# A change to a kernel

A Trainium2 kernel in raw Bass. Each change is traced through the code before it is run; then its result is given, and at the end why.

## The inputs

From the reference program:

~~~python
D_MODEL = 1024
BATCH = 1
SEQ = 1024
DEPTH = 1
LRU_WIDTH = 5 * D_MODEL // 4
LRU_BLOCKS = 16
LRU_BLOCK = LRU_WIDTH // LRU_BLOCKS
CONV_WIDTH = 4
LRU_C = 8.0
RW_HEAD = 64
RW_WIDTH = D_MODEL
RW_HEADS = RW_WIDTH // RW_HEAD
RW_DECAY_LORA = 64
RW_AAA_LORA = 64
RW_MV_LORA = 32
RW_GATE_LORA = 160
RW_LN_EPS = 64e-5
ATT_HEAD = 64
ATT_HEADS = D_MODEL // ATT_HEAD
ATT_KV_HEADS = ATT_HEADS // 4
ATT_GROUP = ATT_HEADS // ATT_KV_HEADS
ATT_WIDTH = ATT_HEADS * ATT_HEAD
KV_WIDTH = ATT_KV_HEADS * ATT_HEAD
WINDOW = 128
BLOCK = 128
D_FF = -(-8 * D_MODEL // (3 * 256)) * 256
N_BRANCH = 3
RMS_EPS = 1e-6
QK_EPS = 1e-6
NEG_INF = -1e30
RW_SIZES = (RW_WIDTH, RW_WIDTH, RW_WIDTH, RW_DECAY_LORA, RW_AAA_LORA, RW_GATE_LORA)
RW_COLS = sum(RW_SIZES)
RW_POINTS = tuple(int(v) for v in np.cumsum(RW_SIZES)[:-1])
IN_SIZES = (LRU_WIDTH, LRU_WIDTH, RW_COLS, ATT_WIDTH, KV_WIDTH, KV_WIDTH, N_BRANCH * D_MODEL)
IN_COLS = sum(IN_SIZES)
~~~

The reference program's inputs, by name, type and shape:

~~~text
x: float32 [1, 1024, 1024]
c: float32 [1, 1024]
w_ada: float32 [1, 1024, 6144]
b_ada: float32 [1, 6144]
w_in: float32 [1, 1024, 10528]
conv_w: float32 [1, 4, 1280]
conv_b: float32 [1, 1280]
lru_wa: float32 [1, 16, 80, 80]
lru_ba: float32 [1, 1280]
lru_wx: float32 [1, 16, 80, 80]
lru_bx: float32 [1, 1280]
lru_lambda: float32 [1, 1280]
w_lru_o: float32 [1, 1280, 1024]
rw_mu: float32 [1, 3360]
rw_w0: float32 [1, 1024]
rw_w2: float32 [1, 64, 1024]
rw_a0: float32 [1, 1024]
rw_a2: float32 [1, 64, 1024]
rw_g2: float32 [1, 160, 1024]
rw_kk: float32 [1, 1024]
rw_ka: float32 [1, 1024]
rw_rk: float32 [1, 1024]
rw_ln_w: float32 [1, 1024]
rw_ln_b: float32 [1, 1024]
rw_v0: float32 [0, 1024]
rw_v1: float32 [0, 1024, 32]
rw_v2: float32 [0, 32, 1024]
w_rw_o: float32 [1, 1024, 1024]
q_gain: float32 [1, 64]
k_gain: float32 [1, 64]
sinks: float32 [1, 16]
w_att_o: float32 [1, 1024, 1024]
w_out: float32 [1, 1024, 1024]
w_ffn_in: float32 [1, 1024, 5632]
w_ffn_out: float32 [1, 2816, 1024]
~~~

## The kernel

This version passes the check below. Parts that the changes do not touch are left out, as marked.

~~~python
import math
from contextlib import ExitStack
import numpy as np
import concourse.bass as bass
from concourse import mybir
F32 = mybir.dt.float32
F32R = mybir.dt.float32r
I32 = mybir.dt.int32
ALU = mybir.AluOpType
ACT = mybir.ActivationFunctionType
AX = mybir.AxisListType
P = 128
T = 1024
D = 1024
KT = D // P
LRU_W, LRU_BLK = 1280, 80
# ... lines 17 to 20 left out
KV_HEADS, HEAD = 4, 64
FF = 2816
FF_GROUP = 2
CHUNK = 64
# ... lines 25 to 32 left out
COL_K = COL_Q + 1024
# ... lines 34 to 54 left out
def constants():
# ... lines 56 to 69 left out
    for lv in range(LEVELS):
        s = 2 ** lv
        at = C_LV + 2 * lv * CHUNK
# ... lines 73 to 75 left out
def gate_pieces(j):
    got = []
    for b in range(LRU_G * P // LRU_BLK):
        b0, b1 = b * LRU_BLK, (b + 1) * LRU_BLK
# ... lines 80 to 87 left out
class Block:
    def __init__(self, name, c, i=0):
        at = BASE[name] + c
        self.slot = at % 2
        self.before = i * PER[name] + at
        self.loads = i * (PER[name] // 2) + at // 2 - STREAM_START // 2
def build(nc, a, out):
    ctx = ExitStack()
    with ctx:
# ... lines 97 to 103 left out
        x_hi = sb("x_hi", [P, KT, T], F32R)
        x_lo = sb("x_lo", [P, KT, T], F32R)
# ... lines 106 to 117 left out
        ps = ctx.enter_context(nc.psum_tensor("ps", [P, 8, 512], F32))
        ident = keep[:, C_ID:C_ID + P]
        headsum = keep[:, C_BD:C_BD + P]
        ones = keep[:, C_ONE:C_ONE + P]
        def carve(sizes):
            at, got = 0, {}
# ... lines 124 to 142 left out
        def made_by(engine, *names):
            got = [sem(n) for n in names]
            engine_sems[engine] += got
            return got if len(got) > 1 else got[0]
# ... lines 147 to 162 left out
        def upto(n):
            return max(n, 0) + 1 if isinstance(n, int) else n + 1
# ... lines 165 to 167 left out
        def load_block(sp, blk, src, width):
# ... lines 169 to 172 left out
            sp.dma_start(dst, src).then_inc(s_w[blk.slot], 16)
        def split_block(pool, blk, n):
            raw, hi, lo = (t[:, blk.slot, 0:n] for t in (w_raw, w_hi, w_lo))
            pool.wait_ge(s_w[blk.slot], blk.loads * 16 + 16)
            pool.wait_ge(s_dense, upto(blk.before - 1))
            wait_alone(pool)
            nc.gpsimd.tensor_copy(hi, raw).then_inc(s_whi, 1)
            pool.wait_ge(s_whi, upto(blk.before + 1))
            nc.gpsimd.tensor_tensor(lo, raw, hi.bitcast(F32), ALU.subtract).then_inc(s_wsplit, 1)
# ... lines 182 to 188 left out
        def dense(pe, blk, width=P, tiles=KT, first=0, ready=None, after=None, used=None):
            pe.wait_ge(s_wsplit, upto(blk.before + 1))
            dst = [ps[0:width, 2 * blk.slot + h, :] for h in range(2)]
            for k in range(tiles):
                if ready is not None:
                    made, before, steps = ready
                    pe.wait_ge(made, upto(before + (k + 1) * steps))
                w = [t[:, blk.slot, k * width:(k + 1) * width] for t in (w_hi, w_lo)]
                x = [[t[:, (first + k) % KT, h * 512:(h + 1) * 512] for h in range(2)] for t in (x_hi, x_lo)]
                ins = three_passes(dst, w, x, k == 0, k == tiles - 1)
                if k == tiles - 1:
                    ins.then_inc(s_dense, 1)
                elif used is not None:
                    ins.then_inc(used, 1)
                if after is not None:
                    after(k)
# ... lines 205 to 221 left out
        def load_parameters(act):
            for src, dst in (("rw_w0", PR_W0), ("rw_a0", PR_A0), ("rw_kk", PR_KK), ("rw_ka", PR_KA), ("rw_rk", PR_RK),
                             ("rw_ln_w", PR_LNW), ("rw_ln_b", PR_LNB)):
                act.dma_start(row_rw[dst:dst + 8, :], a[src][0].rearrange("(t p) -> t p", p=P)).then_inc(s_par, 16)
# ... lines 226 to 229 left out
            for src, dst in (("conv_b", LP_CB), ("lru_ba", LP_BA), ("lru_bx", LP_BX), ("lru_lambda", LP_LAM)):
                act.dma_start(row_lru[dst:dst + LRU_T, :], a[src][0].rearrange("(t p) -> t p", p=P)).then_inc(s_par, 16)
# ... lines 232 to 243 left out
        al, rt = rw["ar"][:, 0:T], rw["ar"][:, T:2 * T]
        chunked = lambda ap: ap.rearrange("p (c n) -> p c n", c=CHUNKS)
        ar = rw["ar"].rearrange("p (s c n) -> p c s n", s=2, c=CHUNKS)
# ... lines 247 to 252 stand in the diff
        y1 = chunked(rw["y1"])
        gt, qq, ffm, SS = chunked(rt), chunked(rw["bn"]), chunked(rw["kt"]), chunked(al)
        HEADS = (slice(0, 64), slice(64, 128))
        def batch(B):
            return slice(B * BATCH, (B + 1) * BATCH)
        def blocks_of(ap, lv, odd):
            return ap.rearrange("p c (b two e) -> p c b two e", two=2, e=2 ** lv)[..., odd, :]
        def bank(B, n, rows=slice(0, P)):
# ... lines 261 to 267 left out
        mask_ready = made_by("dve", "masks_ready")
        (r_lwa, r_kks, r_g, r_bon, r_yt) = made_by("pe", "rw_lora_done", "rw_kk_sums", "rw_g_done", "rw_bonus_sums", "rw_y_transposed")
        (r_tk, r_am, r_x0, r_y1, r_xu, r_ak, r_w, r_qmg, r_s, r_y) = made_by(
            "pe", "tokens_major_done", "pair_products_done", "level0_product_done", "level_product_done", "level_update_done", "ak_v_done",
            "solve_done", "q_m_and_g_done", "state_done", "y_batch_done")
        (a_xp, a_sa, a_sqk, a_gate, a_g, a_exp, a_f, a_wa) = made_by(
            "act", "rw_stream_copied", "rw_sigmoids_ready", "rw_kk_squared", "gate_ready", "rw_g_ready",
            "rw_exponentials", "rw_state_scale", "rw_lora_in_ready")
        (a_tk, a_y1, a_ak, a_yt, a_ysq, a_yr) = made_by(
            "act", "tokens_major_first_half", "level_product_ready", "ak_v_ready", "y_first_chunks",
            "y_squared", "y_root")
        x_id = made_by("pool", "inverse_started")
        (v_mix, v_kn, v_c, v_fin, v_tk, v_am, v_x0, v_xu, v_w, v_qmg, v_s, v_post, v_zero) = made_by(
            "dve", "rw_stream_mixed", "rw_kk_scale_ready", "rw_prep", "rw_bonus_ready", "tokens_major_second_half", "pair_products_ready", "level0_ready",
            "level_ready", "solve_ready", "q_m_and_g_ready", "state_ready", "rw_post", "rw_zeroed")
# ... lines 283 to 293 left out
        ADA_PHASE = 4
        ADA_G = (LRU_G - 1) * ADA_PHASE
        ADA_U = ADA_G // KT
# ... lines 297 to 303 left out
        GROUPS = KV_HEADS
        UNITS = 8
        ALL = GROUPS * UNITS
# ... lines 307 to 320 left out
        squares = at_["sq"].rearrange("p (s n) -> p s n", s=2)
        BANK_O, BANK_X, BANK_D, BANK_S, BANK_P = 0, 1, 2, 4, 6
        FILL = 8
        s_am, s_kfirst = sem("attention_masks_loaded"), sem("k_half_loaded")
        t_half, t_ns, t_vt, t_kt, t_sc, t_pt, t_o = made_by(
            "pe", "projection_half_done", "norm_sums_done", "kv_transposed", "k_transposed_back", "scores_done", "probs_transposed", "attention_out_done")
        t_cp, t_sq, t_rt, t_v, t_e, t_ptc, t_oc, t_k2 = made_by(
            "act", "projection_copied", "head_squares", "head_root", "kv_ready", "exp_done", "probs_t_ready", "attention_out_ready", "k_ready")
        t_rc, t_n, t_d, t_p, t_z, t_dc = made_by("dve", "head_rsqrt", "k_normed", "softmax_steps", "probs_ready", "att_zeroed", "denominator_steps")
        mg = carve([("x2", KT * T), ("mix", KT * T), ("gt", 2 * T), ("t", 2 * T), ("pad", 1536), ("yraw", 2 * T), ("more", T)])
# ... lines 331 to 333 left out
        yraw = [mg["yraw"][:, 0:T], mg["yraw"][:, T:2 * T], mg["more"]]
        Y_SLOTS = len(yraw)
# ... lines 336 to 339 left out
        s_y = [sem(f"y_tile_loaded_{k}") for k in range(Y_SLOTS)]
        s_g = [sem("gate_tile_loaded_0"), sem("gate_tile_loaded_1")]
        s_x2, s_out = sem("x_loaded_again"), sem("out_stored")
# ... lines 343 to 348 stand in the diff
              ("oc0", 4, "w_att_o", 0, y_c, 2), ("oc1", 4, "w_att_o", 512, y_c, 2),
# ... lines 350 to 355 stand in the diff
        LAST_BANK = [2 * ((m + 2) % 4) for m in range(8)]
        FIRST_WITH_X, X_BLOCKS, X_LOADS = 3, (1, 5), (0, 4)
        Y_BLOCKS = ((1, 2, 3), (0, 1, 2, 5))
        Y_TICKS = {ALL - UNITS - 3: (0, 1), ALL - UNITS - 2: (2, 3)}
# ... lines 360 to 362 left out
        for nm, *_ in BR:
            EV0[nm] = _n if nm != "oa0" else -EARLY
            _n = EV0[nm] + 8 * M_EV[nm]
        EV_ALL = _n
        def first_step(n):
            nm = BR[n // 8][0]
            return EV0[nm] + n % 8 * M_EV[nm] + 1
        lam_s = made_by("dve", "lambda_steps")
# ... lines 371 to 394 left out
        def _(sp):
# ... lines 396 to 401 left out
            for part, (n0, n1) in enumerate(ADA_PARTS):
                for n in range(n0, n1):
                    if n >= ADA_SLOTS:
                        sp.wait_ge(ada_acc, upto(n - ADA_SLOTS + 1))
                    src = w_ada[n // 2 * P:(n // 2 + 1) * P, n % 2 * 1024:(n % 2 + 1) * 1024]
                    sp.dma_start(ada_w0[:, n % ADA_SLOTS, :], src).then_inc(s_ada[part], 16)
# ... lines 408 to 423 left out
            def load_gate_weights(g, j):
                for nm, q in (("lru_wa", 0), ("lru_wx", 1)):
                    for b, side, r0, r1, br, o0, o1, bo in PIECES_OF[j]:
                        src = a[nm][0, bass.ds(g * 8 + b, 1), br:br + r1 - r0, bo:bo + o1 - o0].rearrange("o n m -> (o n) m")
                        sp.dma_start(gw[r0:r1, j, q, abs(side), o0:o1], src).then_inc(s_gw[j], 16)
            with sp.Fori(0, TURNS["lru"]) as g:
                for c, (kind, j) in enumerate(LRU_ORDER):
# ... lines 431 to 440 left out
                    if c in (4, 6, 8, 9):
                        first = ADA_PHASE * (4, 6, 8, 9).index(c)
                        for n in range(first, first + ADA_PHASE):
                            sp.wait_ge(ada_acc, upto(g * ADA_G + (ADA_ACC0 + n - 1)))
                            wait_alone(sp)
                            src = w_ada[n % KT * P:(n % KT + 1) * P, bass.ds(g * (ADA_U * 1024) + 1024 * (2 + n // KT), 1024)]
                            sp.dma_start(ada_w1[:, n % 2, :], src).then_inc(s_adb[n % 2], 16)
            for gg in range(GROUPS):
# ... lines 449 to 451 left out
                for s in range(2):
                    src = cols(w_in, COL_K + 256 * s + HEAD * gg, HEAD)
                    sp.dma_start(dst[:, :, s, :], src).then_inc(s_w[b.slot] if s else s_kfirst, 16)
# ... lines 455 to 459 left out
                    sp.dma_start(at_["mask"], a["consts"][:, C_ATT:C_ATT + 512]).then_inc(s_am, 16)
            def load_y(g, part):
                if g < len(BR):
# ... lines 463 to 469 stand in the diff
                    sp.wait_ge(t_oc, upto(ALL))
# ... lines 471 to 477 stand in the diff
                    for t in range(2):
# ... lines 479 to 484 stand in the diff
                    if g >= FIRST_WITH_X and m in X_LOADS:
                        load_x(2 * (g - FIRST_WITH_X) + X_LOADS.index(m))
            for half in range(2):
                wv = a["w_out"][0][half * 512:(half + 1) * 512, :]
                with sp.Fori(0, 4) as i:
                    for c in range(2):
                        load_block(sp, Block(f"wout{half}", c, i), cols(wv, c * P + i * 2 * P, P), P)
# ... lines 492 to 497 left out
            for part in range(2):
                load_up(Block("ffn_first", part), 0, part)
# ... lines 500 to 516 left out
        def _(pool):
            seed(pool, "pool")
            def split_turns(name, sizes):
                with pool.Fori(0, TURNS[name]) as i:
                    for c, n in enumerate(sizes):
                        split_block(pool, Block(name, c, i), n)
            for c, n in enumerate((1024, 1024, 256)):
                split_block(pool, Block("lora", c), n)
            with pool.Fori(0, PAIRS) as i:
                for c in range(6):
                    split_block(pool, Block("rwkv", c, i), 1024)
# ... lines 528 to 531 left out
                        nc.gpsimd.tensor_copy(rw["xx"].rearrange("p (c n) -> p c n", n=CHUNK), eye.unsqueeze(1).broadcast_to([P, 2 * CHUNKS, CHUNK])).then_inc(x_id, 1)
            split_turns("lru", [1024] * (2 * LRU_G))
            for c in range(PER["att"]):
# ... lines 535 to 541 stand in the diff
            for c in range(2):
                split_block(pool, Block("ffn_first", c), 1024)
            split_turns("ffn", [1024] * 6)
            for c in range(4):
                split_block(pool, Block("ffn_last", c), 1024)
        @blockctx.tensor
        def _(pe):
            mm = nc.tensor.matmul
# ... lines 550 to 556 left out
            for k, row in enumerate((row_rw, row_lru)):
# ... lines 558 to 565 left out
            for part, (c0, c1) in enumerate(ADA_COLS):
                half = c0 // 8
                pe.wait_ge(ada_acc, upto(ADA0 - 1 + half))
# ... lines 569 to 593 left out
            with pe.Fori(0, PAIRS) as i:
# ... lines 595 to 607 left out
                def key_squares(k):
# ... lines 609 to 618 left out
                    if k in (4, 5):
                        h = k - 4
                        hs = slice(h * 512, (h + 1) * 512)
                        mm(ps[:, 6 + h, :], rw["lg0"], rw["g0"][:, hs], start=True, stop=False)
                        ins = mm(ps[:, 6 + h, :], rw["lg1"][0:32, :], rw["g1"][0:32, hs], start=False, stop=True)
# ... lines 624 to 626 left out
                dense(pe, Block("rwkv", 3, i), after=key_squares)
                pe.wait_ge(a_xp, upto(XP0 + i * 3 + 3))
                dense(pe, Block("rwkv", 4, i))
                pe.wait_ge(v_kn, upto(i * 2 + 1))
                pe.wait_ge(v_c, upto(i * VC + PREP.index("rk") + 1))
                sums(4, headsum, rw["y1"]).then_inc(r_bon, 1)
# ... lines 633 to 635 left out
                each = [[(c, h, hp) for c in range(B * BATCH, (B + 1) * BATCH) for h, hp in enumerate(HEADS)] for B in range(2)]
                for B in range(2):
# ... lines 638 to 640 left out
                    for j in range(4 * B, 4 * B + 4):
                        tok = slice(j * P, (j + 1) * P)
                        for q, src in enumerate((rw["v"], rw["bn"], rw["kt"], al)):
# ... lines 644 to 651 stand in the diff
                            for hp in HEADS:
                                dst = ps[hp, c // 2, c % 2 * 256 + at:c % 2 * 256 + at + 2 * CHUNK]
                                ins = mm(dst, src[hp, c * CHUNK:(c + 1) * CHUNK], ar[hp, c, :, :], start=True, stop=True)
                        if c % 4 == 3:
                            ins.then_inc(r_am, 1)
                for B in range(2):
                    pe.wait_ge(v_am, upto(i * 6 + 3 * B + 2))
                    wait_alone(pe)
                    for c, h, hp in each[B]:
                        ins = mm(bank(B, 1, hp)[:, c % BATCH, :], am[hp, c, AM_KA, :], tk[hp, c, TK_V, :], start=True, stop=True)
# ... lines 662 to 664 left out
                    for c, h, hp in each[B]:
                        ins = mm(bank(B, 0, hp)[:, c % BATCH, :], am[hp, c, AM_BA, :], ident[hp, hp], start=True, stop=True)
# ... lines 667 to 785 left out
            def project(gg, first, last):
                for step in range(first, last):
# ... lines 788 to 797 left out
                    x = [[t[:, k, h * 512:(h + 1) * 512]] for t in (x_hi, x_lo)]
# ... lines 799 to 801 left out
            def kv_to_tokens(gg, hb):
# ... lines 803 to 805 left out
                elif gg == 0:
# ... lines 807 to 809 left out
                for b in range(4):
                    ins = pe.transpose(ps[:, BANK_X, b * P:(b + 1) * P], at_["kvt"][:, (4 * hb + b) * P:(4 * hb + b + 1) * P], ident)
                ins.then_inc(t_vt, 1)
            def k_back(gg, hb):
                pe.wait_ge(t_n, upto(3 * gg + 3))
                if hb == 0:
                    pe.wait_ge(t_v, upto(2 * gg + 2))
                else:
                    pe.wait_ge(t_k2, upto(2 * gg + 1))
# ... lines 819 to 832 stand in the diff
                pe.wait_ge(t_cp, upto(2 * (3 * gg + t + 1) + 2))
                if U == 0:
                    pe.wait_ge(t_z, upto(5))
# ... lines 836 to 838 left out
                for nn in range(2):
                    n = n0 + nn
                    for h, hp in enumerate(HEADS):
                        ins = mm(ps[:, BANK_S + h, nn * 256:(nn + 1) * 256], aq[gg % 2][hp, t, n * P:(n + 1) * P], ak[hp, gg % 2, n * P:n * P + 256], start=True, stop=True)
                ins.then_inc(t_sc, 1)
            def turn_probs(U):
# ... lines 845 to 848 left out
                for h in range(2):
                    for nn in range(2):
                        for kb in range(2):
                            at = (2 * nn + kb) * P
                            ins = pe.transpose(ps[:, BANK_P + h, at:at + P], asc[:, U % 3, h, nn, kb * P:(kb + 1) * P], ident)
                ins.then_inc(t_pt, 1)
            def weigh_values(U):
# ... lines 856 to 858 left out
                for nn in range(2):
                    for kb in range(2):
                        for h, hp in enumerate(HEADS):
                            at = h * 512 + (2 * nn + kb) * P
                            ins = mm(ps[hp, BANK_O, nn * P:(nn + 1) * P], akv[:, gg % 3, n0 + nn + kb, HEAD:P], apt[:, U % 2, at:at + P], start=kb == 0, stop=kb == 1)
                ins.then_inc(t_o, 1)
            pe.wait_ge(ada_out, upto(TURNS["lru"] * ADA_U + ADA_OUT0))
            def branch_part(step):
                m, h, k = step // 8, step // 4 % 2, step % 4
                blk = Block("oa0", m % 2, m // 2)
# ... lines 869 to 875 stand in the diff
                if k == 3:
                    ins.then_inc(s_dense if h else t_half, 1)
            project(0, 0, 16)
            kv_to_tokens(0, 0)
            project(0, 16, 20)
            kv_to_tokens(0, 1)
            project(0, 20, 34)
            k_back(0, 0)
# ... lines 884 to 890 stand in the diff
                early = 4 * j if nx == GROUPS else None
                if tick < ALL:
                    scores(tick)
                if fill is not None:
                    project(nx, fill, fill + 3)
# ... lines 896 to 898 left out
                if nx < GROUPS and j in (1, 2):
                    kv_to_tokens(nx, j - 1)
                if nx < GROUPS and j in (4, 5):
# ... lines 902 to 907 stand in the diff
                    branch_part(early + 2)
                if 0 <= tick - 3 < ALL:
                    weigh_values(tick - 3)
                if fill is not None:
                    project(nx, fill + 6, fill + 8)
# ... lines 913 to 919 stand in the diff
            def x_tokens(t):
                pe.wait_ge(s_x2, 16 * (t + 1))
                if t >= 2:
# ... lines 923 to 926 left out
            for g, (nm, kts, *_) in enumerate(BR):
                for m in range(8):
                    n = g * 8 + m
                    if n < EARLY:
# ... lines 931 to 937 stand in the diff
                first = (HALF * (len(BR) % 2) + HALF * half) % KT
                for i in range(4):
                    for c in range(2):
                        if half == 0 and i == 0:
# ... lines 942 to 948 stand in the diff
                    ins = mm(ps[:, 4, b:b + 1], x2_acc[:, b * P:(b + 1) * P], ones[:, 0:1], start=True, stop=True)
                ins.then_inc(m_ss, 1)
            def token_factors():
                for b in range(8):
                    pe.wait_ge(m_n, upto(KT + 1 + b))
                    ins = mm(ps[:, 6 + b // 4, b % 4 * P:(b % 4 + 1) * P], ones, x2_diag[:, b, :], start=True, stop=True)
                ins.then_inc(m_ss, 1)
            def shift_products(part):
                blk = Block("ffn_first", part)
                col = ps[:, 5, 0:1] if part == 0 else ps[:, 4, 24:25]
                for k in range(KT):
                    ins = mm(col, w_raw[:, blk.slot, k * P:(k + 1) * P], mod[:, MOD_SH2 + k:MOD_SH2 + k + 1], start=k == 0, stop=k == KT - 1)
                ins.then_inc(m_ss, 1)
            def among_first(k):
                if k == 3:
                    token_sums()
                elif k == 6:
                    token_factors()
                elif k == 7:
                    shift_products(0)
            def among_second(k):
# ... lines 970 to 976 stand in the diff
                pe.wait_ge(m_sil, upto(tile))
                dense(pe, blk_gate, first=HALF, ready=ready)
                pe.wait_ge(m_act, upto(tile))
                dense(pe, blk_up, first=HALF)
            def down(name, c0, i, turn):
                pe.wait_ge(m_hl, upto(turn * 2 + 2))
                for m in range(8):
# ... lines 984 to 991 left out
                    for k in range(FF_GROUP):
                        at = k * 512 + (m % 4) * P
                        w = [t[:, blk.slot, at:at + P] for t in (w_hi, w_lo)]
# ... lines 995 to 997 left out
            with pe.Fori(0, TURNS["ffn"]) as i:
                up(Block("ffn", 0, i), Block("ffn", 1, i), i * 2 + 1, ready=(m_nh, 0, 1))
# ... lines 1000 to 1002 left out
            def last_piece(m, k):
                blk = Block("ffn_last", 2 + m // 4)
                at = k * 512 + (m % 4) * P
# ... lines 1006 to 1036 left out
        def _(act):
# ... lines 1038 to 1055 left out
            for t in range(8):
                fn(xs[:, t, :], xs[:, t, :], ACT.Copy, scale=rstd[:, t:t + 1]).then_inc(p0_act, 1)
            act.wait_ge(lam_s, upto(2))
            fn(rate2, rate, ACT.Exp, scale=-1.0).then_inc(p0_act, 1)
            for k in range(KT):
                act.wait_ge(h_tmp, upto(k + 1))
                fn(x_hi[:, k, :], h_tmpb[:, k % 2, :], ACT.Copy).then_inc(h_hi, 1)
            xp = rw["xp"]
            def copy_stream(blk, count, mixed, width=P):
                act.wait_ge(s_dense, upto(blk.before + 1))
                act.wait_ge(v_mix, upto(mixed))
                fn(halves(xp[0:width, 1:T + 1]), ps[0:width, 2 * blk.slot:2 * blk.slot + 2, :], ACT.Copy).then_inc(a_xp, 1)
# ... lines 1068 to 1076 left out
            with act.Fori(0, PAIRS) as i:
# ... lines 1078 to 1104 left out
                fn(halves(rw["g"]), ps[:, 6:8, :], ACT.Copy).then_inc(a_g, 1)
                gate(0)
                gate(1)
                for B in range(2):
                    act.wait_ge(r_tk, upto(i * 2 + B + 1))
                    for b0 in (4 * B, 4 * B + 2):
# ... lines 1111 to 1116 stand in the diff
                for lv in range(1, LEVELS):
                    for B in range(2):
                        act.wait_ge(r_y1, upto(y1_count(i, lv, B)))
                        fn(blocks_of(y1[:, batch(B), :], lv, 0), blocks_of(bank(B, 2), lv, 0), ACT.Copy).then_inc(a_y1, 1)
# ... lines 1121 to 1126 left out
                for h, hp in enumerate(HEADS):
                    src = ps[0:64, 4:6, :].rearrange("p b (j h n) -> p (b j) h n", j=4, h=2)[:, :, h, :]
                    fn(rw["t2"][hp, :].rearrange("p (j c n) -> p j c n", j=8, c=2)[:, :, 0, :], src, ACT.Copy).then_inc(a_yt, 1)
# ... lines 1130 to 1135 left out
            for g in range(TURNS["lru"]):
                for c, (kind, j) in enumerate(LRU_ORDER):
                    blk = Block("lru", c, g)
                    lp = lambda row: lru_par[:, bass.ds(g * LRU_G + (row + j), 1)]
                    if kind == "x":
# ... lines 1141 to 1143 left out
                        fn(halves(lr["xp"][:, 3:T + 3]), pair_of(blk.slot), ACT.Copy).then_inc(l_ev, 1)
# ... lines 1145 to 1147 left out
                    if j + 1 < LRU_G:
                        fn(halo[0:64, j % 2, :], xa_t[0:64, j + 1, :], ACT.Copy).then_inc(l_halo, 1)
                    if j > 0:
                        fn(halo[64:128, j % 2, :], xa_t[64:128, j - 1, :], ACT.Copy).then_inc(l_halo, 1)
# ... lines 1152 to 1164 left out
            def copy_half(gg, c, h):
# ... lines 1166 to 1176 left out
                fn(tile[:, h * 512:(h + 1) * 512], ps[:, BANK_D + h, :], ACT.Copy).then_inc(t_cp, 1)
            def copy_part(m, h):
                blk = Block("oa0", m % 2, m // 2)
                if h == 0:
                    act.wait_ge(t_half, upto(3 * GROUPS + m + 1))
                else:
                    act.wait_ge(s_dense, upto(blk.before + 1))
                act.wait_ge(t_sc, upto((GROUPS - 1) * UNITS))
                fn(p0[:, m, h * 512:(h + 1) * 512], ps[:, BANK_D + h, :], ACT.Copy).then_inc(t_cp, 1)
            def square(gg, t):
                act.wait_ge(t_cp, upto(6 * gg + 2 * t + 4))
                act.wait_ge(t_ns, upto(gg))
                fn(squares[:, t, :], aq[gg % 2][:, t, :], ACT.Square).then_inc(t_sq, 1)
            def kv_tokens(gg, hb):
# ... lines 1191 to 1193 left out
                fn(akv[:, gg % 3, 1 + 4 * hb:5 + 4 * hb, :], ps[:, BANK_X, :].rearrange("p (b d) -> p b d", b=4), ACT.Copy).then_inc(t_v, 1)
# ... lines 1195 to 1197 left out
            def k_scaled(gg, hb):
# ... lines 1199 to 1201 left out
                fn(ak[:, gg % 2, P + hb * 512:P + (hb + 1) * 512], ps[:, BANK_X, :], ACT.Copy, scale=at_["gk"]).then_inc(t_k2, 1)
            def q_root(gg):
                act.wait_ge(t_ns, upto(gg + 1))
                act.wait_ge(t_d, upto((gg - 1) * UNITS * 5))
                fn(rq[:, gg % 2, :, :, :].rearrange("p t n h -> p (t n h)"), ps[:, BANK_X, 0:32], ACT.Sqrt, scale=1.0 / HEAD, bias=eps_qk).then_inc(t_rt, 1)
# ... lines 1207 to 1215 left out
            def probs_copy(U):
                act.wait_ge(t_pt, upto(U + 1))
                act.wait_ge(t_o, upto(U - 1))
                fn(halves(apt[:, U % 2, :]), ps[:, BANK_P:BANK_P + 2, :], ACT.Copy).then_inc(t_ptc, 1)
            def out_copy(U):
# ... lines 1221 to 1224 left out
                fn(ayc[:, t, n0 * P:(n0 + 2) * P], ps[:, BANK_O, 0:256], ACT.Copy).then_inc(t_oc, 1)
# ... lines 1226 to 1228 left out
            def high_y(g, k):
                act.wait_ge(s_dense, upto(Block(BR[max(g - 1, 0)][0], 0).before))
                n = Y0[g] + k
                act.wait_ge(s_y[n % Y_SLOTS], 16 * (n // Y_SLOTS + 1))
                fn(x_hi[:, HALF * (g % 2) + k, :], yraw[n % Y_SLOTS], ACT.Copy).then_inc(m_hi, 1)
# ... lines 1234 to 1249 left out
            for tick in range(ALL + 3):
                nx, j = tick // UNITS + 1, tick % UNITS
# ... lines 1252 to 1274 left out
            def gate_tile(g, m):
                nm, gi = BR[g][0], BR[g][5]
                act.wait_ge(m_ev, upto(EV0[nm] + (m - 1) * M_EV[nm] if m >= 2 else EV0[nm] - (1 - m) * M_EV[BR[g - 1][0]]))
                act.dma_start(gtl[:, m % 2, :], gates[gi * D + m * P:gi * D + (m + 1) * P, :]).then_inc(s_g[m % 2], 16)
            def x_channels(t):
                act.wait_ge(m_ev, upto(EV0[BR[FIRST_WITH_X][0]]))
                act.wait_ge(m_pe, upto(t + 1))
                fn(x2[:, :, t * P:(t + 1) * P], ps[:, 4 + 2 * (t % 2):6 + 2 * (t % 2), :].rearrange("p b (k n) -> p (b k) n", n=P), ACT.Copy).then_inc(m_xt, 1)
            def high_mix(m):
                act.wait_ge(m_ev, upto(EV0["ob1"] + M_EV["ob1"] * (m + 1)))
                fn(x_hi[:, (HALF * (len(BR) % 2) + m) % KT, :], mix[:, m, :], ACT.Copy).then_inc(m_hi, 1)
# ... lines 1286 to 1308 left out
            def high_unscaled(k):
                fn(x_hi[:, (HALF + k) % KT, :], x2[:, k, :], ACT.Copy, scale=mod[:, MOD_SC2 + k:MOD_SC2 + k + 1]).then_inc(m_hi, 1)
            act.wait_ge(s_dense, upto(Block("wout1", 0).before))
            for k in range(KT):
                if k == KT - 1:
                    act.wait_ge(s_dense, upto(Block("ffn_first", 0).before))
# ... lines 1315 to 1326 left out
            fn(halves(factor), ps[:, 6:8, :], ACT.Copy).then_inc(m_rt, 1)
            for k in range(KT):
# ... lines 1329 to 1331 left out
                else:
                    act.wait_ge(s_dense, upto(Block("ffn_first", 1).before + 1))
                fn(x_hi[:, (HALF + k) % KT, :], mt[:, k % 2, :], ACT.Identity, bias=mod[:, MOD_SH2 + k:MOD_SH2 + k + 1]).then_inc(m_hi, 1)
# ... lines 1335 to 1341 left out
            def hidden_high(tile, t):
                act.wait_ge(m_act, upto(tile + 1))
                fn(hid_hi[:, t, :], mt[:, t, :], ACT.Copy).then_inc(m_hh, 1)
# ... lines 1345 to 1353 left out
            for m in range(8):
                act.wait_ge(m_op, upto(m + 1))
                fn(mix[:, :, m * P:(m + 1) * P], ps[:, LAST_BANK[m]:LAST_BANK[m] + 2, :].rearrange("p b (t n) -> p (b t) n", n=P), ACT.Copy).then_inc(m_o, 1)
        @blockctx.vector
        def _(dve):
# ... lines 1359 to 1409 left out
            for k in range(KT):
# ... lines 1411 to 1415 left out
                v.tensor_tensor(x_lo[:, k, :], h_tmpb[:, k % 2, :], x_hi[:, k, :].bitcast(F32), ALU.subtract).then_inc(h_lo, 1)
# ... lines 1417 to 1423 left out
            def mix_stream(copied, mixed, dst, mu, width=P):
                dve.wait_ge(a_xp, upto(copied))
                x0, x1 = xp[0:width, 0:T], xp[0:width, 1:T + 1]
                v.tensor_tensor(dst, x0, x1, ALU.subtract).then_inc(v_mix, 1)
# ... lines 1428 to 1459 left out
            with dve.Fori(0, PAIRS) as i:
# ... lines 1461 to 1480 left out
                prep("before", v.tensor_tensor(sig, L, sig, ALU.subtract))
# ... lines 1482 to 1504 left out
                dve.wait_ge(r_bon, upto(i + 1))
                v.tensor_tensor(halves(rw["bv"]), ps[:, 4:6, :], halves(rw["v"]), ALU.mult).then_inc(v_fin, 1)
                dve.wait_ge(a_f, upto(i + 1))
# ... lines 1508 to 1513 stand in the diff
                for k in range(4):
                    dve.wait_ge(r_am, upto(i * 4 + k + 1))
                    v.tensor_tensor(rw["am"][:, k * T:(k + 1) * T].rearrange("p (c n) -> p c n", n=2 * CHUNK),
# ... lines 1517 to 1556 left out
                def after(ins):
# ... lines 1558 to 1573 left out
                for h, hp in enumerate(HEADS):
                    src = ps[64:128, 4:6, :].rearrange("p b (j h n) -> p (b j) h n", j=4, h=2)[:, :, h, :]
# ... lines 1576 to 1701 left out
            def low_y(g, k):
                at = HALF * (g % 2) + k
                dve.wait_ge(m_hi, upto(Y0[g] + k + 1))
                v.tensor_tensor(x_lo[:, at, :], yraw[(Y0[g] + k) % Y_SLOTS], x_hi[:, at, :].bitcast(F32), ALU.subtract).then_inc(m_lo, 1)
# ... lines 1706 to 1709 left out
            for tick in range(ALL + 1):
                nx, j = tick // UNITS + 1, tick % UNITS
                if tick < ALL:
                    peaks(tick)
                if tick >= 1:
                    divide(tick - 1)
                if nx < GROUPS and j == 2:
                    k_sums(nx)
                if nx < GROUPS and j == 3:
# ... lines 1719 to 1727 stand in the diff
                dve.wait_ge(s_yc[t], upto(GROUPS * 16))
            def low_mix(m):
                at = (HALF * (len(BR) % 2) + m) % KT
                dve.wait_ge(m_hi, upto(NY + m + 1))
                v.tensor_tensor(x_lo[:, at, :], mix[:, m, :], x_hi[:, at, :].bitcast(F32), ALU.subtract).then_inc(m_lo, 1)
            for g, (nm, kts, _, _, _, gi) in enumerate(BR):
                for m in range(8):
                    if g + 1 < len(BR):
                        for k in range(BR[g + 1][1]):
                            if m == (2, 2, 4, 7)[k]:
                                low_y(g + 1, k)
                    elif 3 <= m < 3 + HALF:
                        low_mix(m - 3)
                    if nm == "oa0" and m < EARLY:
                        continue
                    blk = Block(nm, m % 2, m // 2)
                    partial, acc, t = x2[:, m, :], mix[:, m, :], mt[:, m % 2, :]
                    m0 = EV0[nm] + m * M_EV[nm]
                    dve.wait_ge(s_dense, upto(blk.before + 1))
                    if nm == "oa0":
                        v.tensor_copy(halves(partial), pair_of(blk.slot)).then_inc(m_ev, 1)
                    elif gi is None:
                        if m == 0:
                            dve.wait_ge(t_cp, upto(6 * GROUPS + 2 * EARLY))
# ... lines 1752 to 1774 left out
            def low_unscaled(k):
                dve.wait_ge(m_hi, upto(NY + KT + k + 1))
                at = (HALF + k) % KT
                v.scalar_tensor_tensor(x_lo[:, at, :], x2[:, k, :], mod[:, MOD_SC2 + k:MOD_SC2 + k + 1], x_hi[:, at, :].bitcast(F32), ALU.mult, ALU.subtract).then_inc(m_lo, 1)
# ... lines 1779 to 1817 left out
            for k in range(KT):
# ... lines 1819 to 1822 left out
                dve.wait_ge(m_hi, upto(NY + 2 * KT + k + 1))
                v.scalar_tensor_tensor(x_lo[:, (HALF + k) % KT, :], mt[:, k % 2, :], mod[:, MOD_SH2 + k:MOD_SH2 + k + 1], x_hi[:, (HALF + k) % KT, :].bitcast(F32), ALU.add, ALU.subtract).then_inc(m_nh, 1)
# ... lines 1825 to 1833 left out
            def hidden_low(tile, t):
                dve.wait_ge(m_act, upto(tile + 1))
                dve.wait_ge(m_hh, upto(tile + 1))
                v.tensor_tensor(hid_lo[:, t, :], mt[:, t, :], hid_hi[:, t, :].bitcast(F32), ALU.subtract).then_inc(m_hl, 1)
            def add_down(name, c0, i, turn):
                for m in range(8):
# ... lines 1840 to 1846 left out
                    at = LAST_BANK[m] if name == "ffn_last" else 4 + 2 * (m % 2)
                    v.scalar_tensor_tensor(r, ps[:, at:at + 2, :], mod[:, MOD_G2 + m:MOD_G2 + m + 1], r, ALU.mult, ALU.add).then_inc(m_dn, 1)
# ... lines 1849 to 1875 left out
~~~

## The check

Each version is built for the chip and then run in the instruction-level simulator with its race detector on. The run must end, and the outputs must be finite and agree with the reference within bounds. A version can fail by a data race, a semaphore race, a deadlock, NaN or inf, wrong values, a read of memory that it has not written, or a refusal by the build. The simulator fills memory that was never written with NaN and refuses most reads of bytes that still belong to an earlier tile.

## Change 1, to the kernel above

~~~diff
--- before.py
+++ after.py
@@ -247,6 +247,7 @@
         scratch = arena[:, rw_at["t1"]:rw_at["t1"] + 4 * T]
         tk = scratch.rearrange("p (c q n) -> p c q n", c=CHUNKS, q=4)
         TK_V, TK_B, TK_K, TK_A = range(4)
+        ALL_BY_ACT = 6
         am = rw["am"].rearrange("p (c q n) -> p c q n", c=CHUNKS, q=4)
         AM_BA, AM_BR, AM_KA, AM_KR = range(4)
         xx = rw["xx"].rearrange("p (o c n) -> p o c n", o=2, c=CHUNKS)
@@ -343,6 +344,7 @@
         m_hi, m_sq, m_rt, m_sil, m_hh, m_o = made_by("act", "operand_high", "x2_squared", "x2_root", "silu_ready", "hidden_high", "out_copied")
         m_lo, m_ev, m_xt, m_res, m_n, m_xn, m_nh, m_act, m_hl, m_dn = made_by(
             "dve", "operand_low", "merge_steps", "xT_ready", "residual_ready", "x2_norm_steps", "h2_scaled", "h2_ready", "hidden_ready", "hidden_low", "down_added")
+        y_low = made_by("pool", "first_inputs_low")
         m_pe, m_ss, m_dd, m_op, m_used = made_by("pe", "xT_done", "x2_sums_done", "down_done", "out_transposed", "unscaled_tile_used")
         sh_col, factor = small[:, 60:62], mix[:, 0, :]
         BR = [("oa0", 4, "w_lru_o", 0, y_a, None), ("oa1", 3, "w_lru_o", 512, y_a, None), ("oa2", 3, "w_lru_o", 896, y_a, 0),
@@ -350,6 +352,8 @@
               ("ob0", 4, "w_rw_o", 0, y_b, 1), ("ob1", 4, "w_rw_o", 512, y_b, 1)]
         HALF = KT // 2
         NY = sum(kts for _, kts, *_ in BR)
+        Y_POOL = BR[0][1]
+        N_LOW = NY - Y_POOL
         Y0 = [sum(kts for _, kts, *_ in BR[:g]) for g in range(len(BR))]
         M_EV = {nm: 1 if gi is None else 2 for nm, _, _, _, _, gi in BR}
         FIRST_GATED = 2
@@ -463,7 +467,11 @@
                     _, kts, _, row0, y, _ = BR[g]
                     for k in range(kts)[part]:
                         n = Y0[g] + k
-                        sp.wait_ge(m_lo, upto(n - Y_SLOTS + 1))
+                        last = n - Y_SLOTS
+                        if last >= Y_POOL:
+                            sp.wait_ge(m_lo, upto(last - Y_POOL + 1))
+                        elif last >= 0:
+                            sp.wait_ge(y_low, upto(last + 1))
                         sp.dma_start(yraw[n % Y_SLOTS], y[row0 + k * P:row0 + (k + 1) * P, :]).then_inc(s_y[n % Y_SLOTS], 16)
             def load_x(t):
                 if t == 0:
@@ -471,7 +479,7 @@
                 else:
                     sp.wait_ge(m_pe, upto(t))
                 sp.dma_start(x_in, a["x"][0, t * P:(t + 1) * P, :]).then_inc(s_x2, 16)
-            load_y(0, slice(0, 4))
+            load_y(0, slice(0, Y_SLOTS))
             for g, (nm, kts, wname, row0, _, _) in enumerate(BR):
                 wv = a[wname][0][row0:row0 + kts * P, :]
                 if g == 1:
@@ -479,6 +487,8 @@
                         sp.wait_ge(s_yc[t], upto(GROUPS * 16))
                 for m in range(8):
                     load_block(sp, Block(nm, m % 2, m // 2), cols(wv, m * P, P), P)
+                    if g == 0 and m == 1:
+                        load_y(0, slice(Y_SLOTS, Y_POOL))
                     if m in Y_BLOCKS[g > 0]:
                         k = Y_BLOCKS[g > 0].index(m)
                         load_y(g + 1, slice(k, k + 1))
@@ -535,7 +545,13 @@
                 if c % 3 == 0:
                     pool.wait_ge(s_kfirst, (c // 3 + 1) * 16)
                 split_block(pool, Block("att", c), 1024)
-            for nm, kts, *_ in BR:
+            for c in range(8):
+                split_block(pool, Block("oa0", c % 2, c // 2), BR[0][1] * P)
+                if c == 1:
+                    for k in range(Y_POOL):
+                        pool.wait_ge(m_hi, upto(k + 1))
+                        nc.gpsimd.tensor_tensor(x_lo[:, k, :], yraw[k % Y_SLOTS], x_hi[:, k, :].bitcast(F32), ALU.subtract).then_inc(y_low, 1)
+            for nm, kts, *_ in BR[1:]:
                 split_turns(nm, [kts * P] * 2)
             for half in range(2):
                 split_turns(f"wout{half}", [512] * 2)
@@ -644,8 +660,8 @@
                             ins = pe.transpose(ps[:, j, q * P:(q + 1) * P], src[:, tok], ident)
                     ins.then_inc(r_tk, 1)
                 for quarter in range(4):
-                    pe.wait_ge(a_tk, upto(i * 8 + 2 * quarter + 2))
-                    pe.wait_ge(v_tk, upto(i * 8 + 2 * quarter + 2))
+                    pe.wait_ge(a_tk, upto(i * 10 + (2, 4, 6, 10)[quarter]))
+                    pe.wait_ge(v_tk, upto(i * 6 + (2, 4, 6, 6)[quarter]))
                     wait_alone(pe)
                     for c in range(4 * quarter, 4 * quarter + 4):
                         for src, at in ((rw["bn"], 0), (rw["kt"], 2 * CHUNK)):
@@ -819,14 +835,15 @@
                 for b in range(4):
                     ins = pe.transpose(ps[:, BANK_X, b * P:(b + 1) * P], at_["kh"][:, (4 * hb + b) * P:(4 * hb + b + 1) * P], ident)
                 ins.then_inc(t_kt, 1)
-            def q_norms(gg):
-                pe.wait_ge(t_sq, upto(2 * gg + 2))
-                pe.wait_ge(t_k2, upto(2 * gg + 2))
-                for t in range(2):
-                    for n in range(8):
-                        at = t * 16 + n * 2
-                        ins = mm(ps[:, BANK_X, at:at + 2], squares[:, t, n * P:(n + 1) * P], headsum[:, 0:P:64], start=True, stop=True)
-                ins.then_inc(t_ns, 1)
+            def q_norms(gg, t):
+                pe.wait_ge(t_sq, upto(2 * gg + t + 1))
+                if t == 0:
+                    pe.wait_ge(t_k2, upto(2 * gg + 2))
+                for n in range(8):
+                    at = t * 16 + n * 2
+                    ins = mm(ps[:, BANK_X, at:at + 2], squares[:, t, n * P:(n + 1) * P], headsum[:, 0:P:64], start=True, stop=True)
+                if t == 1:
+                    ins.then_inc(t_ns, 1)
             def scores(U):
                 gg, t, n0 = unit(U)
                 pe.wait_ge(t_k2, upto(2 * gg + 2))
@@ -869,7 +886,7 @@
                 if k == 0:
                     pe.wait_ge(s_wsplit, upto(blk.before + 1))
                     pe.wait_ge(t_cp, upto(6 * GROUPS + 2 * m + h - 1))
-                pe.wait_ge(m_lo, upto(Y0[0] + k + 1))
+                pe.wait_ge(y_low, upto(k + 1))
                 w = [t[:, blk.slot, k * P:(k + 1) * P] for t in (w_hi, w_lo)]
                 x = [[t[:, k, h * 512:(h + 1) * 512]] for t in (x_hi, x_lo)]
                 ins = three_passes([ps[:, BANK_D + h, :]], w, x, k == 0, k == 3)
@@ -884,7 +901,8 @@
             project(0, 34, 42)
             k_back(0, 1)
             project(0, 42, 48)
-            q_norms(0)
+            for t in range(2):
+                q_norms(0, t)
             for tick in range(ALL + 3):
                 nx, j = tick // UNITS + 1, tick % UNITS
                 fill = FILL * j if nx < GROUPS and j < 6 else None
@@ -902,6 +920,8 @@
                     k_back(nx, j - 4)
                 if 0 <= tick - 2 < ALL:
                     turn_probs(tick - 2)
+                if nx < GROUPS and j == 6:
+                    q_norms(nx, 0)
                 if fill is not None:
                     project(nx, fill + 3, fill + 6)
                 if early is not None:
@@ -913,7 +933,7 @@
                 if early is not None:
                     branch_part(early + 3)
                 if nx < GROUPS and j == 6:
-                    q_norms(nx)
+                    q_norms(nx, 1)
             pe.wait_ge(t_oc, upto(ALL))
             pe.wait_ge(t_ptc, upto(ALL))
             pe.wait_ge(t_cp, upto(6 * GROUPS + 2 * EARLY))
@@ -931,7 +951,7 @@
                         continue
                     if n >= EARLY + 2:
                         pe.wait_ge(m_ev, upto(first_step(n - 2)))
-                    dense(pe, Block(nm, m % 2, m // 2), tiles=kts, first=HALF * (g % 2), ready=(m_lo, Y0[g], 1))
+                    dense(pe, Block(nm, m % 2, m // 2), tiles=kts, first=HALF * (g % 2), ready=(m_lo, Y0[g] - Y_POOL, 1) if g > 0 else None)
                     if g >= FIRST_WITH_X and m in X_BLOCKS:
                         x_tokens(2 * (g - FIRST_WITH_X) + X_BLOCKS.index(m))
             for half in range(2):
@@ -942,7 +962,7 @@
                             pe.wait_ge(m_ev, upto(first_step(8 * len(BR) - 2 + c)))
                         else:
                             pe.wait_ge(m_res, upto(half * 8 + i * 2 + c - 1))
-                        dense(pe, Block(f"wout{half}", c, i), tiles=HALF, first=first, ready=(m_lo, NY + HALF * half, 1))
+                        dense(pe, Block(f"wout{half}", c, i), tiles=HALF, first=first, ready=(m_lo, N_LOW + HALF * half, 1))
             def token_sums():
                 pe.wait_ge(m_n, upto(KT - 1))
                 for b in range(8):
@@ -970,7 +990,7 @@
                 if k == 1:
                     shift_products(1)
             pe.wait_ge(m_res, upto(2 * KT - 1))
-            dense(pe, Block("ffn_first", 0), first=HALF, ready=(m_lo, NY + KT, 1), after=among_first)
+            dense(pe, Block("ffn_first", 0), first=HALF, ready=(m_lo, N_LOW + KT, 1), after=among_first)
             pe.wait_ge(m_res, upto(2 * KT))
             dense(pe, Block("ffn_first", 1), first=HALF, after=among_second, used=m_used)
             def up(blk_gate, blk_up, tile, ready=None):
@@ -1111,6 +1131,10 @@
                         for h, hp in enumerate(HEADS):
                             src = ps[0:64, b0:b0 + 2, :].rearrange("p j (q h n) -> p j q h n", q=4, h=2)[:, :, :, h, :]
                             fn(tk[hp, 2 * b0:2 * b0 + 4:2, :, :], src, ACT.Copy).then_inc(a_tk, 1)
+                        if b0 == ALL_BY_ACT:
+                            for h, hp in enumerate(HEADS):
+                                src = ps[64:128, b0:b0 + 2, :].rearrange("p j (q h n) -> p j q h n", q=4, h=2)[:, :, :, h, :]
+                                fn(tk[hp, 2 * b0 + 1:2 * b0 + 4:2, :, :], src, ACT.Copy).then_inc(a_tk, 1)
                 for B in range(2):
                     act.wait_ge(r_ak, upto(i * 2 + B + 1))
                     fn(am[:, batch(B), AM_KA, :], bank(B, 1), ACT.Copy).then_inc(a_ak, 1)
@@ -1508,6 +1532,8 @@
                 for B in range(2):
                     dve.wait_ge(r_tk, upto(i * 2 + B + 1))
                     for b0 in (4 * B, 4 * B + 2):
+                        if b0 == ALL_BY_ACT:
+                            continue
                         for h, hp in enumerate(HEADS):
                             src = ps[64:128, b0:b0 + 2, :].rearrange("p j (q h n) -> p j q h n", q=4, h=2)[:, :, :, h, :]
                             v.tensor_copy(tk[hp, 2 * b0 + 1:2 * b0 + 4:2, :, :], src).then_inc(v_tk, 1)
@@ -1719,9 +1745,6 @@
                     k_norm(nx)
                 if nx < GROUPS and j == 6:
                     q_rsqrt(nx)
-                if tick - 1 in Y_TICKS:
-                    for k in Y_TICKS[tick - 1]:
-                        low_y(0, k)
             v.tensor_scalar(mod[:, MOD_SC2:MOD_SC2 + 8], mod[:, MOD_SC2:MOD_SC2 + 8], 1.0, None, ALU.add).then_inc(ada_fix, 1)
             dve.wait_ge(ada_fix, upto(1))
             for t in range(2):
~~~

### Trace

1. The hunks, in order.
 - New name `ALL_BY_ACT = 6`.
 - New pool semaphore `y_low`; constants `Y_POOL`, `N_LOW`.
 - `load_y` picks `y_low` or `m_lo`. The first call loads three tiles; tile 3 is loaded after oa0 block m=1.
 - Pool: the oa0 splits are unrolled, with four subtractions into `x_lo[:, 0..3]` after c=1.
 - PE: new `a_tk` and `v_tk` thresholds per quarter.
 - PE: `q_norms` is split by t (BANK_X, `t_sq`, `t_k2`, `t_ns`). Its t=0 part moves before `weigh_values` in ticks with j=6.
 - PE: `branch_part` waits on `y_low`; the `ready` bases of `dense` drop by 4.
 - ACT: also copies rows 64:128 of banks 6 and 7 into `tk`; DVE skips `b0 == 6`.
 - DVE: `low_y(0, k)` is removed.

2. Constants. The BR tiles are 4, 3, 3, 4, 4, 4, 4, so NY=26, Y_POOL=4, N_LOW=22. `Y_SLOTS = len(yraw)` is 3. `upto(n)` is n+1 for n≥0, matching one seed per semaphore. `y_low` comes from `made_by("pool", ...)` while the builder runs, before the body that calls `seed(pool, "pool")`, so it is in the seeded list.

3. yraw reuse, run by hand. n=0,1,2: `last` is negative, no wait. n=3: last=0, `y_low` ≥ 2, which is the pool's subtraction of tile 0 from slot 0. n=4, 5, 6 wait for `y_low` 3, 4, 5, the last being tile 3, slot 0 again. n=7: last=4, `m_lo` ≥ upto(1), which is DVE's `low_y(1, 0)`, now the first `m_lo` increment. n=25: last=22, `m_lo` ≥ upto(19), and tile 22 is the 19th DVE tile. ACT also reads yraw. Each subtraction waits on `m_hi`, so ACT's read of that tile precedes the release.

4. Does tile 3 cause a cycle? SP issues it after oa0 blocks m=0 and m=1. The pool must first split c=0 and c=1, and `split_block` at c=1 asks `upto(blk.before - 1)`, all attention blocks consumed. `high_y(0, k)` already waits for that: `upto(Block("oa0", 0).before)`. The last attention block ends with `project(nx, fill + 6, fill + 8)` at fill=40, tick 21. Y_TICKS puts tiles 0 and 1 at tick 21, 2 and 3 at tick 22. Tile 3 then needs SP's two weight loads, the pool's two splits, `m_hi` for tile 0 and `y_low` 2. None needs ACT to be past tile 3 or PE to be in `branch_part` at tick 24. SP's load of m=1 goes into a slot freed by a pool split, with no dependence on y. The chain advances.

5. The pool's next trips. After c=1 it stops until `m_hi` is 5. PE uses oa0 m=0 and m=1, both already split, and waits `y_low` k+1 up to 4. The split at c=2 needs m=0's dense, which comes after `y_low`. No circle. The unrolled `Block("oa0", c % 2, c // 2)` with 512 columns is what `split_turns` gave for c=0,1 and i=0..3.

6. Could the pool's writes to `x_lo[:, k]` meet older PE reads? `m_hi` is incremented only after ACT's wait on `s_dense` for every attention block, so the old readers are done. The next writer of half 0 is `low_y(2, k)`. Its `m_hi` comes from `high_y(2, ...)`, which waits for all oa0 denses, and those follow `y_low`. The operands are SBUF, fp32 with an fp32r output, as in `split_block`. GpSimd touches no PSUM here. The eight-core hazard between consecutive Pool instructions does not arise: the inputs are written by DMA and ACT and covered by a wait.

7. oa0 blocks after EARLY use `ready=None`. In ticks 24 to 31, `branch_part` covers steps 0..31 and has waited for `y_low` 4 (value 5) on the same queue, so both x_hi (through the pool's `m_hi` wait) and x_lo are ready. That closes the missing `ready`.

8. `m_lo` bases. oa1 starts at 4-4=0 and DVE's first increment is its tile 0. ob1: 22-4=18, needing 19..22. The mix tiles begin at N_LOW=22, `low_mix(0)` being the 23rd. wout1 starts at 26; the unscaled tiles at 30, after eight mix tiles. The `m_hi` waits keep NY, since ACT's increments are unchanged. An `m_lo` wait in a line left out cannot be judged.

9. DVE's removed `low_y(0, k)` took waits on `m_hi` 1..4 with it. The next DVE users are `low_y(1, 0)` with `m_hi` ≥ upto(5), and merge steps behind `s_dense`, which imply more. Nothing printed relied on the earlier ones.

10. The `tk` copies. For one pair, `a_tk` has two increments each for b0=0, 2, 4 and four for b0=6: totals 2, 4, 6, 10. `v_tk` has 2, 4, 6, then none. The waits `(2, 4, 6, 10)` and `(2, 4, 6, 6)` match; pair i=1 starts at 10 and 6. Each b0 fills chunks 2·b0 to 2·b0+3, so b0=6 fills 12..15, quarter 3. The new slice `2 * b0 + 1:2 * b0 + 4:2` is 13, 15, exactly what DVE dropped.

11. Is ACT's new write to chunks 13 and 15 safe against older uses? Chunks 12..15 lie in the last T columns of scratch. ACT was already writing 12 and 14 there behind `r_tk`, interleaved in the same 1024-column area that prep used. An operation over that whole buffer must already precede ACT's write; one over part of it is not shown. PSUM: ACT alone reads banks 6 and 7 now, and PE overwrites them only after `a_tk` 10. DVE meanwhile reads banks 4 and 5, or banks 0 to 5 after `r_am`. ACT reading rows 64:128 into either partition half keeps a legal start partition.

12. `q_norms`. For t=0 PE asks `t_sq` 2gg+1 and `t_k2` 2gg+2; for t=1 `t_sq` 2gg+2, then one `t_ns`. The columns t*16+2n cover 0..31 as before. BANK_X was last used by `k_back(nx, 1)` at j=5, and `t_k2` 2gg+2 is ACT's read of it. Between the halves only `weigh_values` runs, on BANK_O. `start=True` groups in separate banks do not clear each other's bits, as the Trainium skill states for zero regions.

13. Can the earlier position deadlock? It now stands before `weigh_values(tick-3)`, whose `t_o` releases `out_copy`. A cycle needs ACT to place `square(nx, 0)` or `k_scaled(nx, 1)` after the tick-6 `out_copy`. The q tile of t=0 ends at step 31, in j=3, and `k_back(nx, 1)` is at j=5, so both inputs exist before j=6. ACT's tick order is left out, so this stays the open point; no printed line shows a cycle.

14. Weighing. The counts, slot reuse and readiness bases close on printed lines. The riskiest new access is the pool's write to `x_lo[:, 0..3]`, closed by `pool.wait_ge(m_hi, upto(k + 1))` behind ACT's `s_dense` wait. The remaining risks are a deadlock through the moved `q_norms(nx, 0)` and an unseen wait on an old count. The forecast is that the version passes.

Verdict before the run: it passes the check (chance of passing: 82 in 100).

### Result

The version passed the check. It also gave the right result on a Trainium2 chip.

## Why change 1 passed

A near version deadlocked:

~~~text
DeadlockException: Deadlock detected!
simulate(): machine quiescent with 19 timeline(s) still parked — deadlock:
  Core 0: PL waits for SP, SP waits for PL.
  The program has branches, so an instruction said to be still to come may never run.
  Core 0: PL is stuck at I-1342 (EventSemaphore, just before kernel.py:179): weights_loaded_1 (Sem1
~~~

From that version to this one:

~~~diff
--- before.py
+++ after.py
@@ -480,5 +480,5 @@
                     sp.wait_ge(m_pe, upto(t))
                 sp.dma_start(x_in, a["x"][0, t * P:(t + 1) * P, :]).then_inc(s_x2, 16)
-            load_y(0, slice(0, 4))
+            load_y(0, slice(0, Y_SLOTS))
             for g, (nm, kts, wname, row0, _, _) in enumerate(BR):
                 wv = a[wname][0][row0:row0 + kts * P, :]
@@ -488,4 +488,6 @@
                 for m in range(8):
                     load_block(sp, Block(nm, m % 2, m // 2), cols(wv, m * P, P), P)
+                    if g == 0 and m == 1:
+                        load_y(0, slice(Y_SLOTS, Y_POOL))
                     if m in Y_BLOCKS[g > 0]:
                         k = Y_BLOCKS[g > 0].index(m)
~~~

The tightest place is the fourth early y tile. `Y_SLOTS` is 3, so tile 3 reuses slot 0, and SP must first pass `sp.wait_ge(y_low, upto(last + 1))`, the value 2. That value comes from Pool's subtraction of tile 0, which stands under `if c == 1:`, after two oa0 splits. Each split first waits for its weights in `split_block`, and SP issues those loads.

In the near version `load_y(0, slice(0, 4))` stood before the branch loop. SP stopped at tile 3 with no oa0 weights issued, while Pool waited for weights before it could raise `y_low`. The message names this pair: "PL waits for SP, SP waits for PL", with Pool stuck on `weights_loaded_1`. It is likely the first oa0 split, though the slot parity is not printed.

The passing version loads three tiles first and puts `load_y(0, slice(Y_SLOTS, Y_POOL))` behind `if g == 0 and m == 1:`, after both weight loads. Tile 3 is then the only early load that waits, and all that Pool needs from SP for `y_low` 2 is already issued. The deciding rule is from the code: SP takes its waits in program order, so a wait must not precede the loads its release depends on.

The trace in hindsight. The forecast was right. Step 4 decided it: it asked whether tile 3 closes a cycle, and placed the load after both oa0 weight loads. Step 5 closed Pool's side. Recounted: `y_low` 2 for n=3, 5 for n=6, `m_lo` upto(19) for n=25, N_LOW 22, and `a_tk` totals 2, 4, 6, 10 all hold. Step 4's slot release, step 11's older uses of scratch, and step 13's ACT order rested on left-out lines. The pass settles the doubts over a missed `m_lo` wait, the `q_norms` deadlock and the scratch overlap for this build; the chip result was also right.

To carry over. When a subtraction moves to a queue that also splits weights, and its result frees a load slot, check that the loading queue issues every weight block standing before that subtraction ahead of its own wait for the slot.
